# A change to a kernel

A Trainium2 kernel in Tile. Each change is traced through the code before it is run; then its result is given, and at the end why.

## The inputs

From the reference program:

~~~python
D_MODEL = 1024
BATCH = 1
SEQ = 1024
DEPTH = 1
GRID_W = 64
CTX_LEN = 256
S5_WIDTH = 512
S5_GROUP_CH = 16
S5_GROUPS = S5_WIDTH // S5_GROUP_CH
S5_STATE = 64
DT_MIN = 1e-3
DT_MAX = 1e-1
CONV_WIDTH = 512
CONV_K = 3
N_EXPERT_GROUPS = 4
EXPERTS_PER_GROUP = 8
N_EXPERTS = N_EXPERT_GROUPS * EXPERTS_PER_GROUP
EXPERT_FF = 512
TOP_K_IN_GROUP = 2
EXPERT_BLOCK = 128
IN_PROJ_WIDTH = S5_WIDTH + 3 * CONV_WIDTH + 2 * D_MODEL
ALPHA = (2.0 * DEPTH) ** 0.25
BETA = (8.0 * DEPTH) ** -0.25
LN_EPS = 1e-6
POS_BASE = 10000.0
kernel_name = 'hybrid_s5_shortconv_hmoe_prefix_block'
~~~

The reference program's inputs, by name, type and shape:

~~~text
x: float32 [1, 1024, 1024]
c: float32 [1, 1024]
ctx: float32 [1, 256, 1024]
c_ctx: float32 [1024]
w_ada: float32 [1, 1024, 6144]
b_ada: float32 [1, 6144]
w_in: float32 [1, 1024, 4096]
s5_log_dt_f: float32 [1, 32]
s5_a_re_f: float32 [1, 32, 64]
s5_a_im_f: float32 [1, 32, 64]
s5_b_re_f: float32 [1, 32, 64, 16]
s5_b_im_f: float32 [1, 32, 64, 16]
s5_c_re_f: float32 [1, 32, 16, 64]
s5_c_im_f: float32 [1, 32, 16, 64]
s5_log_dt_b: float32 [1, 32]
s5_a_re_b: float32 [1, 32, 64]
s5_a_im_b: float32 [1, 32, 64]
s5_b_re_b: float32 [1, 32, 64, 16]
s5_b_im_b: float32 [1, 32, 64, 16]
s5_c_re_b: float32 [1, 32, 16, 64]
s5_c_im_b: float32 [1, 32, 16, 64]
s5_d: float32 [1, 32, 16]
s5_w_glu_val: float32 [1, 512, 1024]
s5_w_glu_gate: float32 [1, 512, 1024]
conv_w: float32 [1, 3, 512]
conv_w_out: float32 [1, 512, 1024]
w_o: float32 [1, 1024, 1024]
ln1_g: float32 [1, 1024]
ln1_b: float32 [1, 1024]
router_w_group: float32 [1, 1024, 4]
router_b_group: float32 [1, 4]
router_w_expert: float32 [1, 1024, 32]
router_b_expert: float32 [1, 32]
exp_w_gate: float32 [1, 32, 1024, 512]
exp_w_up: float32 [1, 32, 1024, 512]
exp_w_down: float32 [1, 32, 512, 1024]
ln2_g: float32 [1, 1024]
ln2_b: float32 [1, 1024]
~~~

## The kernel

This version passes the check below. Parts that the changes do not touch are left out, as marked.

~~~python
import math
from itertools import count
from contextlib import ExitStack
import concourse.bass as bass
import concourse.tile as tile
from concourse import mybir
from concourse.masks import make_identity
from concourse._compat import with_exitstack
F32 = mybir.dt.float32
F32R = mybir.dt.float32r
BF16 = mybir.dt.bfloat16
I32 = mybir.dt.int32
# ... lines 13 to 17 left out
P = 128
T = 1024
D = 1024
NT = T // P
NK = D // P
NE = 32
FF = 512
NPAIR = 16
CH = 8
NJ = T // CH
NJC = 32
ALPHA = 2.0 ** 0.25
EPS = 1e-6
SLOTS = 128
NB = 8
# ... lines 33 to 43 left out
def block_kernel(ctx: ExitStack, tc: tile.TileContext, I, out):
    nc = tc.nc
    V, S, G, PE = nc.vector, nc.scalar, nc.gpsimd, nc.tensor
    def pool(stack, name, bufs=1, **kw):
        return stack.enter_context(tc.tile_pool(name=name, bufs=bufs, reuse_waits="tile", **kw))
    const = pool(ctx, "const")
    scratch = pool(ctx, "scratch", space=DRAM)
    ld = nc.sync.dma_start
    def dram(name, shape, dtype=F32):
        return scratch.tile(shape, dtype, tag=name, name=name)
    def sb(pl, name, shape, dtype=F32, **kw):
        return pl.tile(shape, dtype, tag=kw.pop("tag", name), name=name, **kw)
    xs_d = dram("xs_d", [NT, P, D])
    x1_d = dram("x1_d", [NT, P, D])
    h2_d = dram("h2_d", [T, D])
    y_d = dram("y_d", [2 * T, D])
# ... lines 60 to 65 left out
    ident = sb(const, "ident", [P, P])
# ... lines 67 to 69 left out
    neghalf = sb(const, "neghalf", [P, 1])
# ... lines 71 to 76 left out
    def split(hi, lo, src, eng=None):
        S.activation(hi, src, AF.Copy)
        (eng or V).tensor_tensor(lo, src, hi.bitcast(F32), op=ALU.subtract)
    def mm3(ps, a, b, first, last):
        PE.matmul(ps, a[0], b[0], start=first, stop=False)
        PE.matmul(ps, a[0], b[1], start=False, stop=False)
        PE.matmul(ps, a[1], b[0], start=False, stop=last)
    def ln_stats(pl, src):
        st = sb(pl, "st", [P, 2, 6])
        V.bn_stats(st[:, 0, :], src[:, 0:512])
        V.bn_stats(st[:, 1, :], src[:, 512:1024])
        mv = sb(pl, "mv", [P, 2])
        V.bn_aggr(mv, st)
        ve = sb(pl, "ve", [P, 1])
        V.tensor_scalar(ve, mv[:, 1:2], EPS, None, op0=ALU.add)
        rs = sb(pl, "rs", [P, 1])
        G.tensor_tensor(rs, ve, neghalf, op=ALU.pow)
        return mv[:, 0:1], rs
# ... lines 95 to 118 left out
        are, aim = sa[:, 0:2, :], sa[:, 2:4, :]
# ... lines 120 to 149 left out
        V.tensor_scalar(kk, th, INV2PI, MAGIC, op0=ALU.mult, op1=ALU.add)
        yield
        V.tensor_scalar(kk, kk, MAGIC, None, op0=ALU.subtract)
# ... lines 153 to 156 left out
        V.tensor_scalar(th, th, 0.5, None, op0=ALU.mult)
# ... lines 158 to 170 left out
        V.scalar_tensor_tensor(t1, sn, 1.0, th, op0=ALU.add, op1=ALU.mult)
        yield
        V.tensor_scalar(cs, cs, 1.0, None, op0=ALU.add)
        yield
        V.scalar_tensor_tensor(sn, t1, 2.0, cs, op0=ALU.mult, op1=ALU.mult)
# ... lines 176 to 292 left out
    def ada_sum(d):
        for v in range(2):
            PE.matmul(mt_ps[:, 2 * GN + d, v:v + 1], ACC[d][:, v], ones, start=True, stop=True)
    ACC = []
    PP = {}
    def pos_pe(x):
        if x < len(SEQ) and type(SEQ[x]) is int:
            PP[x] = sb(ps1, "pp", [P, 512])
            PE.matmul(PP[x], sel[:, SEQ[x], :], cemb, start=True, stop=True)
    def pos_pool(x):
        if x < len(SEQ) and type(SEQ[x]) is int:
            G.tensor_tensor(XT[x][:, 0:512], XT[x][:, 0:512], posr, op=ALU.add)
    def ln_a(x):
# ... lines 306 to 311 left out
        MR[x] = ln_stats(lp, xt)
    def ln_n(x):
        if x < len(SEQ):
            XN[x] = sb(lp, "xn", [P, D], bufs=3)
            V.tensor_scalar(XN[x], XT.pop(x), *MR.pop(x), op0=ALU.subtract, op1=ALU.mult)
    TM = {}
    def ln_t(x):
# ... lines 319 to 322 left out
        which = 0 if type(k) is int else 1
        for q in range(2):
            pt = sb(ps1, "tp", [P, 4, P], bufs=3)
            for z in range(4):
                PE.transpose(pt[:, z, :], xn[:, (4 * q + z) * P:(4 * q + z + 1) * P], ident)
            TM[x, q] = sb(lp, "tm", [P, 4, P], bufs=3)
            for z in range(4):
                c = 4 * q + z
                S.activation(TM[x, q][:, z, :], pt[:, z, :], AF.Identity,
                             scale=modT[:, 8 + c, which:which + 1], bias=modT[:, c, which:which + 1])
    def ln_h(x, q, eng):
# ... lines 334 to 336 left out
        off = k * P if type(k) is int else CO + k[1] * P
# ... lines 338 to 340 left out
        eng.tensor_tensor(b, tm, a.bitcast(F32), op=ALU.subtract)
# ... lines 342 to 345 left out
    def gemm_x(i):
# ... lines 347 to 349 left out
        S.activation(uj[:, :, i, :], pu.rearrange("p (g c) -> p g c", c=16), AF.Copy)
    UT, UC = {}, {}
    def ctx_gemm(m):
        pu = sb(ps1, "pu", [P, 512], bufs=2)
        for k in range(NK):
            mm3(pu[:, 0:256], (wuh[:, k, m * P:(m + 1) * P], wul[:, k, m * P:(m + 1) * P]),
                (hh[:, k, CO:T], hl[:, k, CO:T]), k == 0, k == NK - 1)
        UT[m] = sb(lp, "ut", [P, 256])
        S.activation(UT[m], pu[:, 0:256], AF.Copy)
    def ctx_t1(m):
        UC[m] = sb(ep, "ucj", [NJC, 8, CH, 16], bufs=2)
        for q in range(2):
            pt = sb(ps1, "tp", [P, 4, P], bufs=3)
            for z in range(4):
                s_ = 4 * q + z
                PE.transpose(pt[0:NJC, z, :], UT[m][:, s_ * NJC:(s_ + 1) * NJC], ident)
            V.tensor_copy(UC[m][:, :, 4 * q:4 * q + 4, :].rearrange("p g s c -> p s g c"),
                          pt[0:NJC].rearrange("p s (g c) -> p s g c", c=16))
    def ctx_t2(m):
        pt = sb(ps1, "tp", [P, 512], bufs=3)
        for z in range(8):
            PE.transpose(pt[:, z * NJC:(z + 1) * NJC], UC[m][:, z].rearrange("p s c -> p (s c)"), ident[0:NJC, 0:NJC])
# ... lines 372 to 378 left out
    def load_unit(i):
        if i < len(UNITS):
            UW[i] = sb(rawq, "raw", [P, NK, P])
            ld(UW[i], I["w_r"][COL[UNITS[i][0]] + UNITS[i][1]])
# ... lines 383 to 386 left out
    CO = T - 2 * P
# ... lines 388 to 391 left out
    def weave2(*gens):
        live = list(gens)
        while live:
            for g in list(live):
                if next(g, live) is live:
                    live.remove(g)
    load_g(0)
    ld(sa, I["s5_a"])
    load_d(0)
    load_g(1)
    ld(bT, I["b_adaT"])
    ld(posr, I["posr"])
    ld(cemb, I["cemb"])
    ld(sel, I["sel"])
# ... lines 406 to 416 left out
    ld(sbm, I["s5_b"])
    load_x(2)
    def take(g, n):
        for _ in range(n):
            if next(g, MARK) is MARK:
# ... lines 422 to 444 left out
    bTb = bT.unsqueeze(2).to_broadcast([P, 16, 2])
# ... lines 446 to 449 left out
    hp = pool(ph1, "hT", side="right")
    hh = sb(hp, "hh", [P, NK, T], F32R)
    hl = sb(hp, "hl", [P, NK, T], F32R)
# ... lines 453 to 468 left out
    for x, k in enumerate(SEQ):
# ... lines 470 to 473 left out
        if type(k) is int:
# ... lines 475 to 484 left out
        for _ in take(small, 1 if x < 7 else 18 if x == 7 else 3):
            pass
        if k == 6:
            se.close()
            gp = ExitStack()
            rawq = pool(gp, "rawq", 4, side="right")
            wq = pool(gp, "wq", 2, side="right")
# ... lines 492 to 495 left out
    sgp = pool(gp, "sgp", 3, side="right")
    acp = pool(gp, "acp", 1, side="right")
# ... lines 498 to 511 left out
    def post(i, n, pg):
        kind, m = UNITS[i]
        c = slice(n * 512, (n + 1) * 512)
        if kind == "m":
            sg = sb(sgp, "sg", [P, 512])
            S.activation(sg, pg, AF.Sigmoid)
            later(sig_d[m, :, c], sg)
        elif kind == "z":
            if n == 0:
                CV[m] = [sb(*((cvp, "z"), (cvp, "z"), (s5c, "uch"), (s5c, "ucl"))[m], [P, T])]
            S.activation(CV[m][0][:, c], pg, AF.Copy)
        elif kind == "c":
            v = CV[m][0]
            V.tensor_mul(v[:, c], pg, v[:, c])
            if n:
                ac = sb(acp, "ac", [P, T])
                CV[m].append(ac)
                w0, w1, w2 = (cw[:, q, m:m + 1] for q in range(3))
                S.activation(ac, v, AF.Copy, scale=w1)
                L = T - P
                def edge(t_, t0):
                    return t_[:, t0 * P:(t0 + 1) * P].rearrange("p (r j) -> p r j", j=8)
                a0, a7, v0, v7 = edge(ac, 0), edge(ac, 7), edge(v, 0), edge(v, 7)
                for o, a, b in ((ac[:, P:T], v[:, 0:L], w0), (ac[:, 0:L], v[:, P:T], w2),
# ... lines 536 to 543 left out
    def later(dst, src):
        DF.append((dst, src))
# ... lines 546 to 549 left out
    def half(before=(), after=()):
# ... lines 551 to 557 left out
        for f in before:
            next(f, None)
        pg = half_mm(i, n)
        post(i, n, pg)
        for f in after:
            next(f, None)
# ... lines 564 to 567 left out
    ld(scm, I["s5_c"])
    dm = sb(sp, "dm", [32, NPAIR])
    ld(dm, I["s5_d"])
    eye = sb(sp, "eye", [32, 16])
    ld(eye, I["eye"])
    ncim = sb(sp, "ncim", [P, 2, NPAIR, 16])
    QN = 4
    full = [P, QN, CH, 16]
# ... lines 576 to 579 left out
    def cmul(eng, n, q, tab, d, lo, a, b, c_, d_, op_re, op_im):
        sl = slice(QN * q, QN * q + QN)
        def pw(r):
            return tab[:, d, r, sl, lo:lo + CH].unsqueeze(3).to_broadcast(full)
        def mt(ap):
            return ap[:, sl].unsqueeze(2).to_broadcast(full)
        re, im = (sb(sp, f"c{n}{z}", full, bufs=2 - n) for z in "ri")
        x, y = (sb(sp, f"c{n}{z}", full) for z in "xy")
# ... lines 588 to 594 left out
    def prep_v(q, d):
        tab, lo = (pd, 1) if d == 0 else (pa, 0)
        br, bi = bb[:, 0, d], bb[:, 1, d]
        vv = cmul(V, 0, q, tab, d, lo, br, bi, bi, br, ALU.subtract, ALU.add)
        yield
        svh, svl = sb(sp, "svh", [P, 8, 2, 64], F32R), sb(sp, "svl", [P, 8, 2, 64], F32R)
        for r in range(2):
            pt = sb(pst, "t", [P, 4, P])
            for z in range(4):
                PE.transpose(pt[:, z, :], vv[r][:, z].rearrange("p a b -> p (a b)"), ident)
            split(svh[:, :, r], svl[:, :, r], pt.rearrange("p z (g n) -> p (z g) n", g=2))
        for n, s_ in enumerate((svh, svl)):
            later(w_d[q][n, :, :, d * P:(d + 1) * P].rearrange("g s n -> s g n"),
                  s_.bitcast(F32).rearrange("p g r n -> p g (r n)"))
    def prep_r(q):
        kk = sb(sk, "kk", [32, QN, 17, 16])
        sl = slice(QN * q, QN * q + QN)
# ... lines 612 to 615 left out
        V.tensor_tensor(dd, dm[:, sl].unsqueeze(2).to_broadcast([32, QN, 16]),
                        eye.unsqueeze(1).to_broadcast([32, QN, 16]), op=ALU.mult)
        rr = []
        for d in range(2):
            tab, lo = (pa, 1) if d == 0 else (pd, 0)
            cr, ci, ni = scm[:, d], scm[:, 2 + d], ncim[:, d]
            rr.append(cmul(G if d else V, d, q, tab, d, lo, cr, ci, ni, cr, ALU.subtract, ALU.subtract))
        yield
        for d in range(2):
            if d == 0:
                k0 = sb(pst, "t", [P, 512])[0:32, 0:QN * 16].rearrange("p (a b) -> p a b", a=QN)
                for z in range(QN):
                    for n, (d_, r) in enumerate(((0, 0), (0, 1), (1, 0), (1, 1))):
                        PE.matmul(k0[:, z, :], bpd[d_][:, r, z, :], (scm[:, d_] if r == 0 else ncim[:, d_])[:, QN * q + z, :],
# ... lines 630 to 632 left out
            for z in range(4):
                for r in range(2):
                    PE.matmul(pk[0:32, z, :], bpd[d][:, r, z, :],
                              rr[d][r][:, z].rearrange("p a b -> p (a b)"), start=(r == 0), stop=(r == 1))
            dst = kk[:, :, 9:17, :] if d == 0 else kk[:, :, 0:8, :]
            S.activation(dst, pk[0:32].rearrange("p a (t c) -> p a t c", t=CH), AF.Copy)
            rh, rl = (sb(sk, f"r{x}", [P, QN, 2, P], F32R) for x in "hl")
            for r in range(2):
                split(rh[:, :, r], rl[:, :, r], rr[d][r].rearrange("p q a b -> p q (a b)"), G if r else V)
            for n, s_ in enumerate((rh, rl)):
# ... lines 643 to 647 left out
        for n, s_ in enumerate((kh, kl)):
# ... lines 649 to 655 left out
    def ada_to(raw, pl):
        AR["raw"], AR["pl"] = raw, pl
    BR = {}
    def ada_rest(q):
        w = sb(*AR["raw"], [P, NK, P])
        ld(w, I["w_ada"][16 + q])
        yield
        if q % 2 == 0:
            BR[0] = sb(AR["pl"], "br", [1, 2 * P])
            ld(BR[0], I["b_ada"][0:1, 2048 + q * P:2048 + (q + 2) * P])
# ... lines 666 to 674 left out
        PE.matmul(pb[0:1, 0:P], ones, acc, start=True, stop=True)
        c = slice((q % 2) * P, (q % 2 + 1) * P)
# ... lines 677 to 681 left out
    def ada_start():
        g_ = next(aq, None)
        if g_ is not None:
            AQ.append(g_)
            next(g_)
    def ada_slot(more):
        if AC:
            next(AC.pop(0), None)
        if AQ:
            AC.append(AQ.pop(0))
            next(AC[0])
        if more:
            ada_start()
    AC = []
    ada_to((rawq, "raw"), acp)
    HP = 20
    before, after = [[] for _ in range(HP + 8)], [[] for _ in range(HP + 8)]
    for q in range(4):
        v0, v1, r = prep_v(q, 0), prep_v(q, 1), prep_r(q)
        b = 4 * q
        before[b].append(v0)
        before[b + 1].append(v1)
        after[b + 1].append(v0)
        before[b + 2].append(r)
        after[b + 2].append(v1)
        after[b + 3].append(r)
        after[b + 4].append(r)
        before[b + 6 if q < 3 else b + 5].append(r)
        if q < 3:
            after[b + 8].append(prep_m(q))
# ... lines 712 to 730 left out
    def in_a(pr, pt):
        for h in range(2):
            g = 2 * pr + h
            PE.transpose(pt[:, h * P:(h + 1) * P], uj[:, g].rearrange("p s c -> p (s c)"), ident)
# ... lines 735 to 737 left out
    def in_b(pr):
# ... lines 739 to 744 left out
        for h in range(2):
            pv = sb(pst, "t", [P, 512])
            mm3(pv[:, 0:384], (uh[:, h, :], ul[:, h, :]), (wh[:, h, :], wl[:, h, :]), True, True)
            pvs.append(pv)
# ... lines 749 to 752 left out
        for h in range(2):
            S.activation(vj[:, :, h, :], pvs[h][:, 0:256].rearrange("p (a b) -> p a b", a=4), AF.Copy)
# ... lines 755 to 757 left out
    def in_c(pr, pt):
# ... lines 759 to 761 left out
        for dr in range(4):
            PE.transpose(pv[:, dr, :], vj[:, dr].rearrange("p a b -> p (a b)"), ident)
        for dr in range(4):
            PE.transpose(pc[:, dr, :], vjc[:, dr].rearrange("p a b -> p (a b)"), ident[0:NJC, 0:NJC])
        for d in range(2):
            for src, dst, n in ((pv, vs, NJ), (pc, vc, NJC)):
                s_ = src[:, 2 * d:2 * d + 2, :]
                o_ = dst[:, 1:n + 1, :].rearrange("p j (d r q) -> p d r q j", d=2, r=2)[:, d, :, pr, :]
                if n == NJ:
                    S.activation(o_, s_ if d == 0 else s_[:, :, ::-1], AF.Copy)
                else:
                    V.tensor_copy(o_, s_ if d == 0 else s_[:, :, ::-1])
    def scan_step(buf, i):
        cur, new = (buf[:, i + x, :].rearrange("p (d r q) -> p d r q", d=2, r=2) for x in range(2))
        t = [sb(s5w, f"sa{d}", [P, 2, 2, NPAIR], bufs=2) for d in range(2)]
        for d in range(2):
            V.tensor_tensor(t[d], cur[:, d].unsqueeze(2).to_broadcast([P, 2, 2, NPAIR]), kc[:, d], op=ALU.mult)
# ... lines 779 to 784 left out
    for j in range(-2, NPAIR):
        if j == 0:
            next(prep_m(3))
# ... lines 788 to 810 left out
    def steps(n):
        for _ in range(n):
            next(sc_, None)
# ... lines 814 to 826 left out
    def ro_w(pr):
        if pr < NPAIR:
            for h in range(2):
                s_ = slice(64 * h, 64 * h + 64)
# ... lines 831 to 841 left out
    def ro_b(pr):
        r = rpad[pr % 2]
        sh_, sl_ = RS.pop(pr)
        py = sb(pst, "t", [P, 512])[:, 0:256]
        for dr in range(4):
            mm3(py, (sh_[:, dr, :], sl_[:, dr, :]), (r[:, 0, dr, :], r[:, 1, dr, :]), dr == 0, dr == 3)
        yv = uj[:, 2 * pr:2 * pr + 2].rearrange("p g s c -> p (g s c)")
        V.tensor_add(yv, yv, py)
        ro_w(pr + 2)
        if pr % 4 == 3:
            m = pr // 4
            S.activation(ys[:, m].rearrange("p t (g c) -> p t g c", c=16),
# ... lines 854 to 857 left out
    for pr in range(2):
        next(ro_a(pr))
    for j in range(12):
        flush()
        if j:
            next(ro_a(j + 1))
        if j % 2 == 0:
            half()
        next(ro_b(j))
# ... lines 867 to 873 left out
    gt = pool(gts, "gt", 2, side="right")
    ph4 = ExitStack()
    ga = pool(ph4, "ga", 3, side="right")
    yp = pool(ph4, "ya", side="right")
    yh, yl = sb(yp, "yh", [P, 4, T], F32R), sb(yp, "yl", [P, 4, T], F32R)
    gw = pool(ph4, "gw", 2, side="right")
    vp = pool(ph4, "va", side="right")
    vh, vl = sb(vp, "vh", [P, 4, T], F32R), sb(vp, "vl", [P, 4, T], F32R)
    gw2 = pool(ph4, "gw2", 2, side="right")
    pgs = ExitStack()
    psA = pool(pgs, "psA", 2, space=PSUM)
    def ya_t(m):
        for q in range(2):
            pt = sb(pst, "t", [P, 4, P])
            for z in range(4):
                PE.transpose(pt[:, z, :], ys[:, m, 4 * q + z, :], ident)
# ... lines 890 to 892 left out
    def glu_load(m, xs=(1, 2, 0)):
        for x in xs if m < NK else ():
            GR[m, x] = sb(ga, "gr", [P, 4, P])
            ld(GR[m, x], I[WN[x]][m])
# ... lines 897 to 903 left out
    def vb_split(i, eng):
        m, c = i // 2, slice((i % 2) * 512, (i % 2 + 1) * 512)
        split(vh[:, m, c], vl[:, m, c], GR.pop(("v", i)), eng)
    def sig_load(m, n):
        if m < NK:
            SG[m, n] = sb(gt, "sga", [P, 512]), sb(gt, "sgb", [P, 512])
            for t_, r in zip(SG[m, n], (m, 8 + m)):
                ld(t_, sig_d[r, :, n * 512:(n + 1) * 512])
    def glu_mm(m, n, x, ks=range(4)):
# ... lines 913 to 916 left out
        c = slice(n * 512, (n + 1) * 512)
        for k in ks:
            mm3(PS[m, n, x], (a[:, k, :], b[:, k, :]), (rh[:, k, c], rl[:, k, c]), k == 0, k == 3)
    def glu_post(m, n):
# ... lines 921 to 923 left out
        S.activation(sgm, pg, AF.Sigmoid)
        G.tensor_tensor(sgm, sgm, sga, op=ALU.mult)
# ... lines 926 to 932 left out
    next(ro_a(13))
    ya_t(0)
    next(ro_b(12))
    next(ro_a(14))
# ... lines 937 to 939 left out
    next(ro_b(13))
    next(ro_a(15))
# ... lines 942 to 946 left out
    next(ro_b(14))
    next(ro_b(15))
# ... lines 949 to 960 left out
    vb_load(7)
    vb_split(5, G)
    glu_load(0, (0,))
    vb_split(6, V)
    vb_split(7, G)
    for n in range(2):
        glu_mm(0, n, 2)
    glu_split(0, (0,), V)
    for n in range(2):
        sig_load(0, n)
    glu_load(1)
    ro.close()
    mid.close()
    late = pool(ctx, "late")
    g2 = sb(late, "g2b", [P, D])
    tbf = sb(late, "tbf", [P, 2, NE, 3])
    tbi = sb(late, "tbi", [P, 2, NE, 3], I32)
# ... lines 978 to 983 stand in the diff
    iota = sb(late, "iota", [P, 2 * P])
    iotab = sb(late, "iotab", [P, 2 * P], BF16)
    bigp = pool(ctx, "big", NT)
    MG = [sb(bigp, "raw", [P, 2, NK, P], F32R) for _ in range(NT)]
    ld(g2, mod_d[0].partition_broadcast(P))
    gxs = ExitStack()
    gx = pool(gxs, "gx", 2, side="right")
    ada_to((gx, "aw"), gx)
    for m in range(NK):
        glu_split(m + 1)
        glu_load(m + 2)
        if m == 7:
            for n in range(2):
                glu_mm(m, n, 0)
        for n in range(2):
            for x in range(3):
                if (m, n, x) not in PS:
# ... lines 1001 to 1011 left out
    xgs = [sb(gpool, "xg0", [P, D])]
    hip, lop = pool(ctx, "hi", NK), pool(ctx, "lo", NK)
    ph5 = ExitStack()
    o2 = pool(ph5, "o2", 2, side="right")
    op = pool(ph5, "wo", side="right")
    q1 = pool(ph5, "rq", side="right")
    def granule(dtype=F32R, x=0):
        a, b = (hip, lop) if x < NK else (hi2, lo2)
        return sb(a, "hi", [P, D], dtype), sb(b, "lo", [P, D], dtype)
    OW, WO = [], []
    for i in range(NK):
        OW.append(sb(lop, "lo", [P, D]) if i < 4 else sb(o2, ("tt", "x1")[i % 2], [P, D]))
        ld(OW[i], I["w_o"][i])
        if i == 3:
            flush()
    def wo_make(i, e1, e2):
        e1.tensor_tensor(OW[i], OW[i], g2, op=ALU.mult)
        WO.append(granule())
# ... lines 1030 to 1037 left out
        wo_make(i, G if i in (3, 6) else V, G if i == 4 else V)
    lg = sb(q1, "lg", [P, NT, 36])
    NX = 3
    G.memset(xgs[0], 0.0)
# ... lines 1042 to 1048 left out
    ld(l1g, I["ln1_g"].partition_broadcast(P))
    ld(l1b, I["ln1_b"].partition_broadcast(P))
    bc = {}
    for n, nm in ((1, "sh2"), (2, "sc2")):
        bc[nm] = sb(op, nm, [P, D])
        ld(bc[nm], mod_d[n].partition_broadcast(P))
    V.tensor_scalar(bc["sc2"], bc["sc2"], 1.0, None, op0=ALU.add)
    rw = sb(op, "rw", [P, NK, 36])
    ld(rw, I["w_rt"])
    rb = sb(op, "rb", [P, 36])
    ld(rb, I["b_rt"].partition_broadcast(P))
    ii = sb(o2, "ht", [P, NK, P], bufs=1)[:, 0:2].rearrange("p a b -> p (a b)").bitcast(I32)
    G.iota(ii, [[1, 2 * P]], base=0, channel_multiplier=0)
    V.tensor_copy(iota, ii)
    V.tensor_copy(iotab, ii)
    i128 = sb(q1, "i128", [P, 8])
    V.tensor_scalar(i128, iota[:, 0:8], -BIG, None, op0=ALU.add)
    io8 = iota[:, 0:8]
    pid = sb(q1, "pid", [P, 1], I32)
    G.iota(pid, [[0, 1]], base=0, channel_multiplier=1)
# ... lines 1069 to 1071 left out
    V.tensor_scalar(lt, iota[:, 0:P], pidf, None, op0=ALU.is_gt)
    onb = sb(q1, "onb", [P, P], BF16)
    V.memset(onb, 1.0)
    mb = sb(q1, "mb", [P, NT, NE], BF16)
    V.tensor_scalar(vals[:, :, :, 0].rearrange("p a b -> p (a b)"), pidf.to_broadcast([P, 2 * NT]), 1.0, None, op0=ALU.add)
    V.tensor_copy(vals[:, :, :, 1], iota[:, 0:NT].unsqueeze(2).to_broadcast([P, NT, 2]))
    V.tensor_copy(vals[:, :, :, 2], iota[:, 0:2].unsqueeze(1).to_broadcast([P, NT, 2]))
    def pick(pl, i, eng=V):
        rr = sb(pl, "rr", [P, 2, 6, NE], BF16, bufs=3)
        return rr, eng.tensor_tensor(rr, k2[:, i].unsqueeze(2).to_broadcast([P, 2, 6, NE]),
                                   vals[:, i].unsqueeze(3).to_broadcast([P, 2, 6, NE]), op=ALU.mult)
    def place(pl, i, b0, rr, ps, hold=None):
        oa = sb(pl, "oa", [P, 2, 2 * P], BF16, bufs=3)
        if b0:
            yield V.scalar_tensor_tensor(oa, iota.unsqueeze(1).to_broadcast([P, 2, 2 * P]), float(SLOTS * b0),
                                         rank[:, i].unsqueeze(2).to_broadcast([P, 2, 2 * P]), op0=ALU.add, op1=ALU.is_equal)
        else:
            for x in range(2):
                yield V.tensor_scalar(oa[:, x], iotab, rank[:, i, x:x + 1], None, op0=ALU.is_equal)
        if hold is not None:
            hold.append((i, oa, rr))
        else:
            place_pe(i, oa, rr, ps)
    def place_pe(i, oa, rr, ps):
        for x in range(2):
            for b in range(2):
                PE.matmul(ps[b], oa[:, x, b * P:(b + 1) * P], rr[:, x].rearrange("p f e -> p (f e)"),
                          start=(i == 0 and x == 0 and b == 0), stop=(i == NT - 1 and x == 1 and b == 1))
    def decode(pl, ps, out, ints):
        us = []
        for b in range(2):
            v = ps[b].rearrange("p (f e) -> p f e", f=6)
            u = sb(pl, f"u{b}", [P, 6, NE], bufs=1) if pl else sb(gt, "sgm", [P, 6, NE])
            us.append(u)
            V.tensor_copy(u[:, 0:2], v[:, 0:2])
            V.scalar_tensor_tensor(u[:, 0], u[:, 1], float(P), u[:, 0], op0=ALU.mult, op1=ALU.add)
            for dst in (out, ints)[::-1] if ints is not None else (out,):
                V.tensor_scalar(dst[:, b, :, 0], u[:, 0], -1.0, None, op0=ALU.add)
            yield
        for b, u in enumerate(us):
            V.tensor_copy(u[:, 2:6], ps[b].rearrange("p (f e) -> p f e", f=6)[:, 2:6])
            V.scalar_tensor_tensor(u[:, 2], u[:, 2], float(T), u[:, 0], op0=ALU.mult, op1=ALU.add)
            for dst in (out, ints) if ints is not None else (out,):
                V.tensor_scalar(dst[:, b, :, 1], u[:, 2], -1.0, None, op0=ALU.add)
            V.tensor_tensor(u[:, 3], u[:, 3], u[:, 4], op=ALU.add)
            V.tensor_tensor(out[:, b, :, 2], u[:, 3], u[:, 5], op=ALU.add)
# ... lines 1118 to 1121 left out
    def route(i0, n):
        def t(name, *w):
            return sb(q1, name, [P, 4] + list(w))[:, 0:n]
        def bro(ap, w):
            return ap.to_broadcast([P, n, w])
        def first_max(src, w, mx, oh):
            io = i128[:, 0:w].unsqueeze(1).to_broadcast([P, n, w])
            tmp, idx = t(f"tmp{w}", w), t(f"idx{w}", 1)
            yield V.tensor_reduce(mx, src, axis=AX.X, op=ALU.max)
            yield V.tensor_tensor(tmp, src, bro(mx, w), op=ALU.is_equal)
            yield V.scalar_tensor_tensor(tmp, tmp, -BIG, io8[:, 0:w].unsqueeze(1).to_broadcast([P, n, w]), op0=ALU.mult, op1=ALU.add)
            yield V.tensor_reduce(idx, tmp, axis=AX.X, op=ALU.min)
            yield V.tensor_tensor(oh, io, bro(idx, w), op=ALU.is_equal)
        ts = slice(i0, i0 + n)
# ... lines 1136 to 1138 left out
        k2r = sb(gt, "sgm", [P, n, 2, NE])
        es4 = k2r[:, :, 0, :].rearrange("p n (g e) -> p n g e", g=4)
        es, e2 = t("es", 8), t("e2", 8)
        yield V.tensor_tensor(es4, el.rearrange("p n (g e) -> p n g e", g=4), go.unsqueeze(3).to_broadcast([P, n, 4, 8]), op=ALU.mult)
# ... lines 1143 to 1146 left out
        for x, o_ in enumerate((o1, o2_)):
            yield V.tensor_tensor(k2[:, ts, x].rearrange("p n (g e) -> p n g e", g=4), go.unsqueeze(3).to_broadcast([P, n, 4, 8]),
                                  o_.unsqueeze(2).to_broadcast([P, n, 4, 8]), op=ALU.mult)
        yield V.tensor_tensor(mb[:, ts], k2[:, ts, 0], k2[:, ts, 1], op=ALU.add)
        pr = misc[:, 128:128 + 4 * NE].rearrange("p (n e) -> p n e", e=NE)
        ge, w1, w2, rs = t("ge", 4), t("w1", 2), t("w2", 2), t("rs", 1)
        yield V.tensor_tensor(ge, gl, bro(gm, 4), op=ALU.subtract)
        yield V.tensor_tensor(w1[:, :, 0:1], m2, m1, op=ALU.subtract)
        S.activation(ge, ge, AF.Exp)
        S.activation(w1[:, :, 1:2], w1[:, :, 0:1], AF.Exp)
        yield STOP
        for i in range(n):
            for j in range(i0 + i):
                PE.matmul(pr[:, i, :], onb, mb[:, j, :], start=(j == 0), stop=False)
            PE.matmul(pr[:, i, :], lt, mb[:, i0 + i, :], start=(i0 + i == 0), stop=True)
        yield STOP
        yield V.memset(w1[:, :, 0:1], 1.0)
        yield V.tensor_reduce(rs, w1, axis=AX.X, op=ALU.add)
        gs = t("gs", 1)
        yield V.tensor_reduce(gs, ge, axis=AX.X, op=ALU.add)
        yield V.tensor_tensor(rs, rs, gs, op=ALU.mult)
        yield V.reciprocal(rs, rs)
        yield V.tensor_tensor(w1, w1, bro(rs, 2), op=ALU.mult)
        yield V.tensor_copy(vals[:, ts, :, 3], w1)
        yield V.tensor_tensor(w2, w1, vals[:, ts, :, 3], op=ALU.subtract)
        yield V.tensor_copy(vals[:, ts, :, 4], w2)
        yield V.tensor_tensor(vals[:, ts, :, 5], w2, vals[:, ts, :, 4], op=ALU.subtract)
        yield V.tensor_tensor(k2r, k2[:, ts], pr[:, 0:n].unsqueeze(2).to_broadcast([P, n, 2, NE]), op=ALU.mult)
        yield V.tensor_reduce(rank[:, ts], k2r, axis=AX.X, op=ALU.add)
    def tables(i0, n, eng, hold=None):
        for i in range(i0, i0 + n):
            rr, op_ = pick(q1, i, eng)
            yield op_
            yield from place(q1, i, 0, rr, tabp, hold)
    def affine(dst, src, mu, rs, gain, bias, eng):
        V.scalar_tensor_tensor(dst, src, mu, gain, op0=ALU.subtract, op1=ALU.mult)
        if eng is V:
            V.scalar_tensor_tensor(dst, dst, rs, bias, op0=ALU.mult, op1=ALU.add)
        else:
            S.activation(dst, dst, AF.Copy, scale=rs)
            G.tensor_tensor(dst, dst, bias, op=ALU.add)
    def gemm_o(i, mid=()):
        mid = dict(mid)
        pm = [sb(ps5, f"pm{n}", [P, 512], bufs=2) for n in range(2)]
        for k, n in [(k, n) for k in range(NK) for n in range(2)] if i < NT - 1 else [(k, n) for n in range(2) for k in range(NK)]:
# ... lines 1192 to 1196 left out
    def stats(src, out, st=None, fill=()):
        if st is None:
            st = sb(o2, "st", [P, 2, 6], bufs=4)
            for n in range(2):
                V.bn_stats(st[:, n, :], src[:, n * 512:(n + 1) * 512])
                yield
        mv = sb(o2, "mv", [P, 2], bufs=4)
        V.bn_aggr(mv, st)
        yield
        ve = sb(o2, "ve", [P, 1], bufs=4)
        V.tensor_scalar(ve, mv[:, 1:2], EPS, None, op0=ALU.add)
        yield
        rs = sb(o2, "rs", [P, 1], bufs=4)
        G.tensor_tensor(rs, ve, neghalf, op=ALU.pow)
        for _ in range(4):
            next(fill, None) if fill else None
        out.extend((mv[:, 0:1], rs))
    def affine_h(dst, src, mu, rs, gain, bias):
        a, b = slice(0, 640), slice(640, 1024)
        for c in (b, a):
            V.scalar_tensor_tensor(dst[:, c], src[:, c], mu, gain[:, c], op0=ALU.subtract, op1=ALU.mult)
        S.activation(dst[:, b], dst[:, b], AF.Copy, scale=rs)
        G.tensor_tensor(dst[:, b], dst[:, b], bias[:, b], op=ALU.add)
        V.scalar_tensor_tensor(dst[:, a], dst[:, a], rs, bias[:, a], op0=ALU.mult, op1=ALU.add)
    def stage_a(i, fill=()):
        pm = PM.pop(i)
        xa = XA_.pop(i)
        tt = sb(o2, "tt", [P, D])
        for n in range(2):
            c = slice(n * 512, (n + 1) * 512)
            V.scalar_tensor_tensor(tt[:, c], xa[n], ALPHA, pm[n], op0=ALU.mult, op1=ALU.add)
            yield
        o = []
        yield from stats(tt, o, fill=fill)
# ... lines 1231 to 1233 left out
        ld(x1_d[i], X1[i])
    def stage_b(i, fill=()):
        x1 = X1.pop(i)
        o = []
        yield from stats(x1, o, fill=fill)
        h2 = H2[i] = sb(o2, "h2", [P, D])
        if i < 6:
            affine(h2, x1, *o, bc["sc2"], bc["sh2"], G)
# ... lines 1242 to 1245 left out
    def stage_ab(i, fill):
        pm = PM.pop(i)
        xa = XA_.pop(i)
        tt = sb(o2, "tt", [P, D])
        st = sb(o2, "st", [P, 2, 6], bufs=4)
        for n in range(2):
            c = slice(n * 512, (n + 1) * 512)
            V.scalar_tensor_tensor(tt[:, c], xa[n], ALPHA, pm[n], op0=ALU.mult, op1=ALU.add)
            V.bn_stats(st[:, n, :], tt[:, c])
        o = []
        x1 = sb(o2, "x1", [P, D])
        for _ in stats(tt, o, st, fill):
            pass
# ... lines 1259 to 1261 left out
        ld(x1_d[i], x1)
        o = []
        for _ in stats(x1, o, fill=fill):
            pass
# ... lines 1266 to 1268 left out
    HT = {}
    def stage_c1(i):
        ht = HT[i] = sb(o2, "ht", [P, NK, P], bufs=1)
        h2 = H2.pop(i)
        for q in range(2):
            pt = sb(ps5, "tp", [P, 4, P], bufs=2)
            for z in range(4):
                PE.transpose(pt[:, z, :], h2[:, (4 * q + z) * P:(4 * q + z + 1) * P], ident)
            S.activation(ht[:, 4 * q:4 * q + 4], pt, AF.Copy)
    def stage_c2(i):
        ht = HT.pop(i)
        pl = PL[i] = misc[:, 36 * (i % 3):36 * (i % 3) + 36]
        for k in range(NK):
            PE.matmul(pl, ht[:, k, :], rw[:, k, :], start=(k == 0), stop=(k == NK - 1))
    def logits(i, pl):
        V.tensor_add(lg[:, i, :], pl, rb)
        yield
    def weave(main, side, lead=0):
        for _ in range(lead):
            next(main, None)
        live = [main, side]
        while live:
            for g in list(live):
                if next(g, live) is live:
                    live.remove(g)
    POOL_LO = ((1, 1), (3, 1), (4, 1), (5, 1))
    RAW = {}
    seq = [8 * (x % 4) + x // 4 for x in range(NE)]
    order = []
# ... lines 1298 to 1308 stand in the diff
    def first_hi(x):
        i, n = divmod(x, 2)
        GR.append(granule())
        S.activation(GR[x][0], RAW[0, i][:, n * D:(n + 1) * D], AF.Copy)
    def first_lo(x, eng):
        i, n = divmod(x, 2)
        eng.tensor_tensor(GR[x][1], RAW[0, i][:, n * D:(n + 1) * D], GR[x][0].bitcast(F32), op=ALU.subtract)
        SP[0, i, n] = GR[x]
    def gather(xg, e, b):
        if e < NE:
            G.indirect_dma_start(out=xg, out_offset=None, in_=h2_d,
                                 in_offset=bass.IndirectOffsetOnAxis(ap=tbi[:, b, seq[e], 0:1], axis=0),
                                 bounds_check=T - 1, oob_is_err=False)
    PM = {}
    none = iter(())
    PL = {}
    def until_stop(g):
        for x in g:
            if x is STOP:
                return
            yield x
    def run(g):
        for _ in g:
            pass
# ... lines 1333 to 1339 left out
    held = []
# ... lines 1341 to 1344 left out
    for s in range(NT):
        if s + 1 < NT:
            load_xa(s + 1)
        if s == 2:
            ld(g2, mod_d[3].partition_broadcast(P))
# ... lines 1350 to 1359 left out
        if s >= 1:
            m.append(stage_a(s - 1, fill))
        if s >= 2:
            m.append(logits(s - 2, PL[s - 2]))
        if s >= 1:
            m.append(stage_b(s - 1, fill))
# ... lines 1366 to 1378 left out
    place_held()
    run(until_stop(r1))
    for x in range(5, 8):
        first_hi(x)
    take_lo(range(3), G)
    weave2(until_stop(r2), chain(tables(3, 1, G, held), r1))
    run(until_stop(r2))
    place_held()
    take_lo((3,), G)
    weave2(tables(4, 3, G), r2)
    run(tables(7, 1, G))
    dec = decode(None, tabp, tbf, tbi)
    next(dec)
    gather(xgs[0], 0, 0)
    run(dec)
    pc = misc[:, 128:128 + NE]
    for i in range(NT):
        PE.matmul(pc, onb, mb[:, i, :], start=(i == 0), stop=(i == NT - 1))
# ... lines 1397 to 1402 stand in the diff
    V.tensor_tensor(nbp[:, 0:NE - 1], nbs[:, 0:NE - 1], nbs[:, 1:NE], op=ALU.max)
    ph5.close()
    gts.close()
    mo = ExitStack()
    psm = pool(mo, "psm", space=PSUM)
    xgp = pool(mo, "xg", side="right")
    ws_ = ExitStack()
    wk = pool(ws_, "wk", side="right")
    hi2, lo2 = pool(mo, "hi2", 2), pool(mo, "lo2", 2)
    xos = [sb(xgp, f"xo{i}", [P, D]) for i in range(2)]
    xgs += [sb(xgp, f"xg{i}", [P, D]) for i in range(1, NX)]
    def spl(e, i, parts=(0, 1), refill=True):
        if e >= NE:
            return
        for n in parts:
            a, b = granule(x=next(gi) % (NK + 2))
            split(a, b, RAW[e, i][:, n * D:(n + 1) * D], G if (i, n) in POOL_LO else V)
            SP[e, i, n] = (a, b)
# ... lines 1421 to 1424 left out
    def piece(e, i, k, n):
        z, w = n * k // D, n * k % D
        return tuple(t_[:, w:w + n] for t_ in SP[e, i, z])
    def xhalf(xg, q, nm="x"):
        x = q if nm == "x" else 0
        xh, xl = sb(wk, f"{nm}h{x}", [P, 4, P], F32R), sb(wk, f"{nm}l{x}", [P, 4, P], F32R)
        pt = sb(psm, "tp", [P, 4, P], bufs=2)
        for z in range(4):
            PE.transpose(pt[:, z, :], xg[:, (4 * q + z) * P:(4 * q + z + 1) * P], ident)
# ... lines 1434 to 1436 left out
        for z in range(4):
            mm3(ps_, (xs[0][:, z, :], xs[1][:, z, :]), piece(e, 2 * q + o, z, FF), q == 0 and z == 0, q == 1 and z == 3)
    def act(pgu, nm="sg"):
        sg = sb(wk, nm, [P, FF])
        S.activation(sg, pgu[0], AF.Silu)
        V.tensor_mul(sg, sg, pgu[1])
        return sg
    def hsplit(hf, a="hh", b="hl"):
        a, b = sb(wk, a, [P, 4, P], F32R), sb(wk, b, [P, 4, P], F32R)
        pt = sb(psm, "tp", [P, 4, P], bufs=2)
        for k in range(4):
            PE.transpose(pt[:, k, :], hf[:, k * P:(k + 1) * P], ident)
        split(a, b, pt)
        return a, b
    def down(e, hs, py):
        for k in range(4):
            w = piece(e, 4 + k // 2, k % 2, D)
# ... lines 1454 to 1464 stand in the diff
        xs = xhalf(xos[e % 2], q, "o")
# ... lines 1466 to 1472 stand in the diff
        V.tensor_copy(sh[:, 0:NB - 3], full[:, 3:NB, seq[e], :])
        V.tensor_copy(full[:, 2:NB - 1, seq[e], :], sh[:, 0:NB - 3])
        gather(xos[0], e, 1)
        def tr(src, nm, n):
            o = sb(wk, nm, [P, 4, P])
            pt = sb(psm, "tp", [P, 4, P], bufs=2)
            for z in range(4):
                PE.transpose(pt[:, z, :], src[:, (4 * n + z) * P:(4 * n + z + 1) * P], ident)
            S.activation(o, pt, AF.Copy)
            return o
        for q in range(2):
            xt = tr(xos[0], "xf", q)
            for o in range(2):
                for z in range(4):
                    PE.matmul(banks[o], xt[:, z, :], wf[2 * (2 * q + o) + z // 2][:, (z % 2) * FF:(z % 2 + 1) * FF],
                              start=(q == 0 and z == 0), stop=(q == 1 and z == 3))
# ... lines 1489 to 1497 stand in the diff
            NBV[e] = load_nb(e)
        return NBV[e]
# ... lines 1500 to 1506 stand in the diff
    XB = xhalf(xgs[0], 1)
    for e in range(1, NX):
        G.memset(xgs[e], 0.0)
        gather(xgs[e], e, 0)
    for o in range(2):
        part(0, 0, o, XA, GU[0][o])
    for x in xos:
        G.memset(x, 0.0)
    take_lo((4, 5), V)
    for e in range(2):
        nb = get_nb(e)
        with tc.If(nb > 1):
# ... lines 1519 to 1530 stand in the diff
            XA = xhalf(xgs[(e + 1) % NX], 0)
        part(e, 1, 1, XB, A[1])
        spl(e + 1, 1)
        with tc.If(get_nb(e) > 1):
            over(e, 1, B)
            sgo = act(B, "so")
        sg = act(A)
        spl(e, 4)
        if nxt:
            part(e + 1, 0, 0, XA, B[0])
        hs = hsplit(sg)
        if e + 2 < NE:
# ... lines 1543 to 1548 stand in the diff
            part(e + 1, 0, 1, XA, B[1])
        with tc.If((load_pair(e) if nxt else get_nb(e)) > 1):
            with tc.If(get_nb(e) > 1):
                h_ = hsplit(sgo, "oh0", "ol0")
                banks = [sb(psm, "tp", [P, 512], bufs=2) for _ in range(2)]
                down(e, h_, banks)
                emit(banks, e, 1)
            if nxt:
                with tc.If(get_nb(e + 1) > 1):
                    over(e + 1, 0, A)
# ... lines 1559 to 1605 stand in the diff
    f = {k: np.asarray(v) for k, v in inputs.items()}
    c = np.ascontiguousarray
    o = {}
    o["x"] = c(f["x"][0].reshape(NJ, CH, D).transpose(1, 0, 2))
    o["ctx"] = c(f["ctx"][0].reshape(NJC, CH, D).transpose(1, 0, 2).reshape(2, P, D))
    o["cvec"] = c(np.stack([f["c"][0].reshape(NK, P), f["c_ctx"].reshape(NK, P)], -1).transpose(1, 0, 2))
    o["w_ada"] = c(f["w_ada"][0].reshape(NK, P, 48, P).transpose(2, 1, 0, 3))
    o["b_ada"] = c(f["b_ada"])
    o["b_adaT"] = c(f["b_ada"][0, :2048].reshape(16, P).T)
    w = f["w_in"][0]
    o["w_u"] = c(w[:, :512].reshape(4, 2, P, 512).transpose(0, 2, 1, 3))
    o["w_r"] = c(w[:, 512:].reshape(NK, P, 28, P).transpose(2, 1, 0, 3))
    def hn(a):
        return a.reshape((NPAIR, P) + a.shape[2:]).swapaxes(0, 1)
    a = []
    for nm in ("s5_a_re", "s5_a_im"):
        a += [hn(f[f"{nm}_{d}"][0]) for d in "fb"]
    a += [hn(np.repeat(f[f"s5_log_dt_{d}"][0][:, None], 64, 1)) for d in "fb"]
    o["s5_a"] = c(np.stack(a, 1))
    o["s5_b"] = c(np.stack([hn(f[f"s5_b_{r}_{d}"][0]) for r in ("re", "im") for d in "fb"], 1))
    o["s5_c"] = c(np.stack([hn(f[f"s5_c_{r}_{d}"][0].transpose(0, 2, 1)) for r in ("re", "im") for d in "fb"], 1))
    o["s5_d"] = c(f["s5_d"][0].reshape(NPAIR, 32).T)
# ... lines 1628 to 1631 left out
    for n in ("ln1_g", "ln1_b", "ln2_g", "ln2_b"):
# ... lines 1633 to 1635 left out
    ex = np.empty((NE, 6, P, 2048), f["exp_w_gate"].dtype)
    for x, n in enumerate(("exp_w_gate", "exp_w_up")):
        ex[:, x:4:2] = f[n][0].reshape(NE, 2, 4, P, FF).transpose(0, 1, 3, 2, 4).reshape(NE, 2, P, 2048)
    ex[:, 4:6] = f["exp_w_down"][0].reshape(NE, 2, 2, P, D).transpose(0, 1, 3, 2, 4).reshape(NE, 2, P, 2048)
    o["w_exp"] = ex
# ... lines 1641 to 1652 left out
def _build(nc, arrays):
    I = {n: nc.dram_tensor(f"in_{n}", a.shape, mybir.dt.from_np(a.dtype), kind="ExternalInput").ap()
         for n, a in arrays.items()}
    out = nc.dram_tensor("out_0", (NT, P, D), F32, kind="ExternalOutput").ap()
    with tile.TileContext(nc) as tc:
        block_kernel(tc, I, out)
def kernel(**inputs):
# ... lines 1660 to 1667 left out
    return np.ascontiguousarray(o.transpose(1, 0, 2)).reshape(1, T, D)
~~~

## The check

Each version is built for the chip and then run in the instruction-level simulator with its race detector on. The run must end, and the outputs must be finite and agree with the reference within bounds. A version can fail by a data race, a semaphore race, a deadlock, NaN or inf, wrong values, a read of memory that it has not written, or a refusal by the build. The simulator fills memory that was never written with NaN and refuses most reads of bytes that still belong to an earlier tile. Tile gives a tile its slot at its first write; tiles of one tag take their slots in the order in which the code first writes them, while other ready work may be reordered; a deadlock over slots is found when the kernel is built. The race detector takes semaphore waits and drains, with what follows from them, as order. Queue order serves between TensorE's matmuls and transposes, except in the row-tile case below; on another engine it does not order a compute instruction's write after an earlier compute instruction's read, whatever the distance. It also counts as data races, when nothing orders them, two engines on one PSUM bank and 32-partition quadrant, reads included; two matmuls from different row tiles of one tiling mode into one bank and quadrant; and two Pool instructions in which different Q7 cores both read or both write the same 16 partitions, the cores being counted from each operand's start partition. A wait on an engine's compute instruction covers its earlier compute instructions. Most reads of SBUF or PSUM bytes last written under another tensor's name are refused, padding included.

## Change 1, to the kernel above

~~~diff
--- before.py
+++ after.py
@@ -978,6 +978,7 @@
     nbi = sb(late, "nbi", [P, NE], I32)
     nbm = sb(late, "nbm", [P, 1], I32)
     nbp = sb(late, "nbp", [P, NE], I32)
+    nbr = sb(late, "nbr", [P, 1], I32)
     rank = sb(late, "rank", [P, NT, 2])
     k2 = sb(late, "k2", [P, NT, 2, NE], BF16)
     vals = sb(late, "vals", [P, NT, 2, 6], BF16)
@@ -1298,11 +1299,20 @@
     for e in range(NE + 1):
         order += [(e, 0), (e, 1), (e - 1, 4), (e - 1, 5), (e, 2), (e, 3)]
     ahead = iter([x for x in order if 0 <= x[0] < NE])
+    XL = []
     def dma_w():
         x = next(ahead, None)
         if x is not None:
             RAW[x] = sb(bigp, "raw", [P, 2 * D])
             ld(RAW[x], I["w_exp"][seq[x[0]], x[1]])
+        elif len(XL) < 5:
+            t_ = sb(bigp, "raw", [P, 2, D])
+            if len(XL) < 4:
+                ld(t_, x1_d[2 * len(XL):2 * len(XL) + 2].rearrange("t p d -> p t d"))
+            else:
+                ld(t_[:, 0], I["ln2_g"].partition_broadcast(P))
+                ld(t_[:, 1], I["ln2_b"].partition_broadcast(P))
+            XL.append(t_)
     GR = []
     SP = {}
     gi = count(NK)
@@ -1397,6 +1407,8 @@
     V.tensor_scalar(nbi, pc, 127.0, None, op0=ALU.add)
     V.tensor_scalar(nbi, nbi, 7, None, op0=ALU.logical_shift_right)
     V.tensor_reduce(nbm, nbi, axis=AX.X, op=ALU.max)
+    V.tensor_scalar(nbr, nbm, -1.0, None, op0=ALU.add)
+    V.tensor_tensor(nbr, nbr, nbi[:, seq[NE - 1]:seq[NE - 1] + 1], op=ALU.max)
     by_seq = nbi.rearrange("p (g m) -> p m g", g=4)
     nbs = sb(q1, "nbs", [P, NE], I32)
     V.tensor_copy(nbs.rearrange("p (m g) -> p m g", g=4), by_seq)
@@ -1454,11 +1466,15 @@
             for n in range(2):
                 c = slice(n * 512, (n + 1) * 512)
                 mm3(py[n], (hs[0][:, k, :], hs[1][:, k, :]), (w[0][:, c], w[1][:, c]), k == 0, k == 3)
-    def emit(py, e, b):
+    def weigh(py, e, b):
         yt = sb(wk, "yt", [P, D])
         for n in range(2):
             c = slice(n * 512, (n + 1) * 512)
             V.scalar_tensor_tensor(yt[:, c], py[n], tbf[:, b, seq[e], 2:3], g2[:, c], op0=ALU.mult, op1=ALU.mult)
+        return yt
+    def emit(py, e, b):
+        scatter(weigh(py, e, b), e, b)
+    def scatter(yt, e, b):
         G.indirect_dma_start(out=y_d, out_offset=bass.IndirectOffsetOnAxis(ap=tbi[:, b, seq[e], 1:2], axis=0),
                              in_=yt, in_offset=None, bounds_check=2 * T - 1, oob_is_err=False)
     def over(e, q, banks):
@@ -1466,7 +1482,7 @@
         for o in range(2):
             part(e, q, o, xs, banks[o])
     full = xgs[0][:, 0:NB * NE * 3].rearrange("p (b e f) -> p b e f", b=NB, e=NE)
-    def more(e, banks):
+    def more(e, banks, banks2):
         sh = sb(wk, "shift", [P, NB - 2, 3])
         V.tensor_copy(tbf[:, 1, seq[e], :], full[:, 2, seq[e], :])
         V.tensor_copy(tbi[:, 1, seq[e], :], full[:, 2, seq[e], :])
@@ -1489,9 +1505,9 @@
         ht = tr(act(banks, "so"), "xf", 0)
         for k in range(4):
             for n in range(2):
-                PE.matmul(ybank[n], ht[:, k, :], wf[8 + k][:, n * 512:(n + 1) * 512],
+                PE.matmul(banks2[n], ht[:, k, :], wf[8 + k][:, n * 512:(n + 1) * 512],
                           start=(k == 0), stop=(k == 3))
-        emit(ybank, e, 1)
+        emit(banks2, e, 1)
     NBV = {}
     def get_nb(e):
         if e not in NBV:
@@ -1500,7 +1516,7 @@
     def load_pair(e):
         return nc.values_load(nbp[0:1, e:e + 1], min_val=0, max_val=NB)
     def load_nb(e):
-        return nc.values_load(nbi[0:1, seq[e]:seq[e] + 1] if e >= 0 else nbm[0:1, :], min_val=0, max_val=NB)
+        return nc.values_load(nbi[0:1, seq[e]:seq[e] + 1] if type(e) is int else e[0:1, :], min_val=0, max_val=NB)
     GU = [[sb(psm, f"{x}{i}", [P, FF]) for x in "gu"] for i in range(2)]
     ybank = [sb(psm, f"y{n}", [P, 512]) for n in range(2)]
     XA = xhalf(xgs[0], 0)
@@ -1519,12 +1535,32 @@
             gather(xos[e], e, 1)
     take_lo((6, 7), G)
     gather(xgs[0], NX, 0)
+    zt = sb(wk, "yt", [P, D])
+    G.memset(zt, 0.0)
+    scatter(zt, NE - 1, 0)
     nb = get_nb(0)
     with tc.If(nb > 1):
         over(0, 0, GU[1])
     spl(1, 0)
+    YT = []
+    def y_load(i):
+        for n, y in enumerate(YT[i]):
+            ld(y, y_d[n * T + i * P:n * T + (i + 1) * P, :])
+    def y_raw():
+        y = sb(bigp, "raw", [P, 2, D])
+        YT.append((y[:, 0], y[:, 1]))
     for e in range(NE):
         nxt = e + 1 < NE
+        if not nxt:
+            nby = load_nb(nbr)
+            y_raw()
+            with tc.If(nby < 2):
+                y_load(0)
+            tk = sb(wk, "tk", [P, NT])
+            V.scalar_tensor_tensor(tk, iota[:, 0:NT], -float(P), tbf[:, 0, seq[e], 0:1].to_broadcast([P, NT]), op0=ALU.mult, op1=ALU.add)
+            oh = xgs[2]
+            for i in range(NT):
+                V.tensor_scalar(oh[:, i * P:(i + 1) * P], iota[:, 0:P], tk[:, i:i + 1], None, op0=ALU.is_equal)
         A, B = GU[e % 2], GU[(e + 1) % 2]
         part(e, 1, 0, XB, A[0])
         if nxt:
@@ -1543,6 +1579,14 @@
             with tc.If(get_nb(e + 2) > 1):
                 gather(xos[e % 2], e + 2, 1)
         spl(e, 5)
+        if not nxt:
+            for _ in range(2):
+                y_raw()
+            for _ in range(3, NT):
+                YT.append(granule(F32, next(gi) % (NK + 2)))
+            with tc.If(nby < 2):
+                for i in range(1, NT):
+                    y_load(i)
         if nxt:
             XB = xhalf(xgs[(e + 1) % NX], 1)
             gather(xgs[(e + 1) % NX], e + 1 + NX, 0)
@@ -1559,47 +1603,73 @@
         down(e, hs, ybank)
         spl(e + 1, 2)
         spl(e + 1, 3)
-        emit(ybank, e, 0)
+        if nxt:
+            emit(ybank, e, 0)
         spl(e + 2, 0)
-    XL = []
-    for i in range(4):
-        XL.append(sb(bigp, "raw", [P, 2, D]))
-        ld(XL[i], x1_d[2 * i:2 * i + 2].rearrange("t p d -> p t d"))
-    l2 = sb(bigp, "raw", [P, 2, D])
-    ld(l2[:, 0], I["ln2_g"].partition_broadcast(P))
-    ld(l2[:, 1], I["ln2_b"].partition_broadcast(P))
-    wf = sum([list(granule(F32)) for _ in range(6)], [])
-    nbx = load_nb(-1)
-    with tc.If(nbx > 2):
-        tp = [ybank[0][:, b * 192:(b + 1) * 192] for b in range(2)]
-        for b0 in range(2, NB, 2):
-            for i in range(NT):
-                rr, _ = pick(wk, i)
-                for _ in place(wk, i, b0, rr, tp):
+    wf = sum([list(y) for y in YT[2:]], [])
+    nbx = load_nb(nbm)
+    with tc.If(nby > 1):
+        with tc.If(nbx > 2):
+            tp = [GU[1][0][:, b * 192:(b + 1) * 192] for b in range(2)]
+            for b0 in range(2, NB, 2):
+                for i in range(NT):
+                    rr, _ = pick(wk, i)
+                    for _ in place(wk, i, b0, rr, tp):
+                        pass
+                for _ in decode(wk, tp, full[:, b0:b0 + 2], None):
                     pass
-            for _ in decode(wk, tp, full[:, b0:b0 + 2], None):
-                pass
-        for e in range(NE):
-            nb = load_nb(e)
-            with tc.If(nb > 2):
-                for i in range(12):
-                    ld(wf[i], I["w_exp"][seq[e], i // 2, :, (i % 2) * D:(i % 2 + 1) * D])
-                with tc.For_i(2, nb, 1):
-                    more(e, GU[0])
+            for e in range(NE):
+                nb = load_nb(e)
+                with tc.If(nb > 2):
+                    for i in range(12):
+                        ld(wf[i], I["w_exp"][seq[e], i // 2, :, (i % 2) * D:(i % 2 + 1) * D])
+                    with tc.For_i(2, nb, 1):
+                        more(e, GU[0], GU[1])
+        for i in range(NT):
+            y_load(i)
+    def y_add(i):
+        if i < NT:
+            G.tensor_tensor(YT[i][0], YT[i][0], YT[i][1], op=ALU.add)
+    def y_sum(i):
+        if i < NT:
+            V.scalar_tensor_tensor(XL[i // 2][:, i % 2], XL[i // 2][:, i % 2], ALPHA, YT[i][0], op0=ALU.mult, op1=ALU.add)
+    def y_pe(i):
+        if i < NT:
+            for n in range(2):
+                c = slice(n * 512, (n + 1) * 512)
+                PE.matmul(GU[i % 2][n], ident, XL[i // 2][:, i % 2, c], start=True, stop=False)
+                PE.matmul(GU[i % 2][n], oh[:, i * P:(i + 1) * P], yt[:, c], start=False, stop=True)
+    def bias(i):
+        x2 = YT[i][0]
+        G.tensor_tensor(x2, x2, XL[4][:, 1], op=ALU.add)
+        ld(out[i], x2)
+    for i in range(3):
+        y_add(i)
+    y_sum(0)
+    y_sum(1)
+    yt = weigh(ybank, NE - 1, 0)
+    y_pe(0)
+    y_pe(1)
+    for i in range(NT):
+        st = sb(wk, "st", [P, 2, 6], bufs=2)
+        for n in range(2):
+            V.bn_stats(st[:, n, :], GU[i % 2][n])
+        mv, ve, rs = sb(wk, "mv", [P, 2], bufs=2), sb(wk, "ve", [P, 1], bufs=2), sb(wk, "rs", [P, 1], bufs=2)
+        V.bn_aggr(mv, st)
+        V.tensor_scalar(ve, mv[:, 1:2], EPS, None, op0=ALU.add)
+        G.tensor_tensor(rs, ve, neghalf, op=ALU.pow)
+        y_sum(i + 2)
+        for n in range(2):
+            c = slice(n * 512, (n + 1) * 512)
+            V.scalar_tensor_tensor(YT[i][0][:, c], GU[i % 2][n], mv[:, 0:1], XL[4][:, 0, c], op0=ALU.subtract, op1=ALU.mult)
+        y_pe(i + 2)
+        S.activation(YT[i][0], YT[i][0], AF.Copy, scale=rs)
+        if i:
+            bias(i - 1)
+        y_add(i + 3)
+    bias(NT - 1)
     m1.close()
     ws_.close()
-    tl_ = pool(mo, "tail", 2, side="right")
-    for i in range(NT):
-        ys_ = granule(F32)
-        for n, y in enumerate(ys_):
-            ld(y, y_d[n * T + i * P:n * T + (i + 1) * P, :])
-        xa = XL[i // 2][:, i % 2]
-        ya, x2 = sb(tl_, "ya", [P, D]), sb(tl_, "x2", [P, D])
-        G.tensor_tensor(ya, ys_[0], ys_[1], op=ALU.add)
-        V.scalar_tensor_tensor(ya, xa, ALPHA, ya, op0=ALU.mult, op1=ALU.add)
-        mu, rs = ln_stats(tl_, ya)
-        affine(x2, ya, mu, rs, l2[:, 0], l2[:, 1], V)
-        S.dma_start(out[i], x2)
     mo.close()
 def _layout(inputs):
     import numpy as np
~~~

### Trace

1. The hunks, in diff order.
 - `nbr`: a [P,1] I32 tile in `late`.
 - `dma_w`: once the weights run out, it loads up to five "raw" tiles of `bigp`, four from `x1_d` and one with ln2 gain and bias.
 - `nbr` is computed as max(nbm - 1, nbi of the last expert).
 - `emit` is split into `weigh` and `scatter`.
 - `more` takes `banks2` in place of `ybank`.
 - `load_nb` accepts a tile.
 - `zt`, tag "yt", is zeroed and scattered to the rows of expert 31, block 0.
 - At e=31: `y_raw`, `y_load(0)`, `tk`, and a one-hot `oh` in `xgs[2]`.
 - After `spl(e, 5)` at e=31: two more raw tiles, five granules, loads 1 to 7.
 - The last block-0 `emit` is dropped.
 - The tail adds y in SBUF, forms the sum in `GU` by PE, then normalizes.

2. `nbr` arithmetic. nbm - 1.0 and max are on small int32 values, which the Vector engine's fp32 compute holds exactly (below 2^24, per the Trainium skill's VectorE page). The column `nbi[:, seq[31]:seq[31]+1]` is [P,1], like `nbr`. If nby < 2, then nbm <= 2 and expert 31 has at most one block. Otherwise `nby > 1`. The two conditions are complementary, so exactly one set of `y_load` runs.

3. Can an early `y_load` miss a scatter? With nby < 2, the blocks in existence are 0 and 1 of experts 0 to 30 and block 0 of 31. Block 1 of e is emitted in iteration e, inside `with tc.If(get_nb(e) > 1)`, and block 0 at its end; for e=30 both precede `y_load(0)` in the code. Block 0 of 31 stays in `ybank` and its rows of `y_d` hold the zeros of `scatter(zt, NE - 1, 0)`. With nb31=2, nby=2, and loads come after iteration 31's block-1 emit. With nbm=3, they come after `more`. Every row of `y_d` is written by a scatter before it is read, and `y_d` is a Tile tensor, so the read waits on the writes. Closed.

4. Raw slots, eight in `bigp`. The order of weights is (e,0),(e,1),(e-1,4),(e-1,5),(e,2),(e,3), and the splits run in the same order: in iteration 30, (31,1),(30,4),(30,5),(31,2),(31,3), with (31,0) at the end of iteration 29. At the top of e=31 only raw (31,4) and (31,5) remain unsplit. Five `XL` plus one `y_raw` plus those two is 8. The other two `y_raw` come after `spl(e, 4)` and `spl(e, 5)`, giving 5+3=8. Does this wait on itself? The freed slots depend on splits earlier in code, none of which reads a Y tile. The refill count stands in lines left out (1421 to 1424); with eight loads in flight and one refill per split, 8+190=198 calls against 192 weights give six spare calls, and five are used.

5. Granules. `next(gi) % (NK + 2)` walks a ring of 10 pairs. Expert 31's (31,0) to (31,3) take eight, then (31,4),(31,5) take four at k to k+3. The five YT take k+4 to k+8, which reuse the slots of k-6 to k-2, pieces of (31,1) to (31,3). Their last reads are `part(e, 1, 0/1, ...)` and `over(e, 1, B)`, both earlier in iteration 31. Live at most 4+5=9 of 10. No cycle. YT has 1+2+5=8 entries; `wf` from YT[2:] is 6*2=12 pieces of [P,1024], which is what `more` indexes (8+k up to 11).

6. Is `xgs[2]` free for `oh`? Expert 31 uses 31%3=1. Expert 29 used 29%3=2 and its halves were transposed in iterations 28 and 29. Gathers with e >= 32 do nothing, so nothing later writes it. `full` aliases `xgs[0]` only. `oh` is [P,1024]=8*128 columns, exact. The Vector writes come after the PE reads by a tracked dependency.

7. One-hot values. tk = -128*i + token. For an empty slot token = -1, giving -1, -129 and so on, none equal to iota 0..127. For token 300: i=2 gives 44, one match. The matmul gives out[t] = sum over slots p of oh[p,t]*yt[p], which is the scatter by token. A token occurs at most once per expert. Could an empty slot inject NaN? `xgs` were memset to 0 and later hold finite rows; the weight in `tbf` column 2 is 0, so yt is 0 there. Multiplying by 0 in `oh` is then also finite.

8. PSUM. `y_pe` writes `GU[i % 2][n]`, each 512 fp32, one bank: first matmul start=True, second start=False with stop=True, groups in separate banks. No foreign start falls between on the same bank. At e=31, A=GU[1] and B=GU[0]; `act(A)`, `act(B)` precede. `y_pe(i + 2)` follows bn_stats and the subtract that read the same banks, so tile dependencies order it; Vector against PE on one bank is serialized by Tile. `tp` and `banks2` now use GU[1], leaving `ybank` for `weigh`; two slices of 192 columns fit in 512, with a single start in that bank per round as before. `act(banks, "so")` reads GU[0] before GU[1] is written.

9. Operands. fp32 `ident` and `oh` as stationary, fp32 `XL` and `yt` as moving: one dtype, K=128. The subtract has one PSUM input, GU, and one SBUF, XL[4], legal by the Trainium skill's PSUM page (at most one PSUM tensor input). Pool touches YT, XL[4], rs, ve, neghalf: SBUF.

10. Loop order in the tail. y_add 0,1,2; y_sum 0,1; then at i=0 y_sum(2), y_add(3); i=1 y_sum(3), y_add(4); i=5 y_sum(7) after y_add(7) at i=4; i=6,7 skip. YT[i][0] is overwritten at i after y_sum(i) read it. `bias(i - 1)` follows the scale by rs of i-1. Result: (s-mu)*gain*rs + bias, as before. `yt` has one buffer, and no later tile of tag "yt" is made after the last weigh, so it lives to y_pe(7).

11. Tiles written first inside an If: YT's slot waits lie in the nby<2 branch, and the nby>1 branch writes again. Whether the waits are repeated there depends on Tile's handling of branches, which the printed lines do not show; the earlier `over` tiles are likewise first written inside Ifs, but are not rewritten in a sibling branch. This stays an open but small doubt. In either branch, the readers see written bytes.

12. Space: wk gains tk, st, mv, ve, rs, under 1 KiB, `late` 4 bytes plus padding; the tail pool is gone. The total cannot be formed from the printed lines. `m1.close()`, then `ws_.close()`, then `mo.close()` keep their order.

13. Weighing: slots, rows, banks and indices all add up, often exactly. The riskiest new access is the early read of `y_d` before expert 31 finishes, closed by the zero scatter together with the `nby < 2` guard and the PE add of `yt`. The forecast is a pass, with doubt left on branch-first slots and the unseen refill lines.

Verdict before the run: it passes the check (chance of passing: 76 in 100).

### Result

The version passed the check.

## Why change 1 passed

A near version deadlocked:

~~~text
DeadlockException: Deadlock detected!
Tile hi_19270 (needed by I-19280, BassTileConditionalBlock from kernel.py::1587) is waiting for a slot of tag 'hi' (without tag= or offset=, a tile's tag is its name) of pool 'hi' (bufs=8); only 4 of that tag's slots are held (by hi_19243, hi_19247, hi_19260, hi_19264), but this control-flow block can't start until as many are free as its body uses.
If the tiles on a line above must be live at the same time, raise bufs= for their tag or give some of them another tag.
  line 1735, in kernel: _build(nc, arrays)
  line 1727, in _build: with tile.TileContext(nc) as tc:
~~~

From that version to this one:

~~~diff
--- before.py
+++ after.py
@@ -1584,5 +1584,5 @@
                 y_raw()
             for _ in range(3, NT):
-                YT.append(granule(F32))
+                YT.append(granule(F32, next(gi) % (NK + 2)))
             with tc.If(nby < 2):
                 for i in range(1, NT):
~~~

The place most likely to break is where the five y granules are first written inside `with tc.If(nby < 2):`. The message gives the deciding rule, here for tiles first written inside the block and fewer than the tag's slots: a control-flow block cannot start until as many slots of a tag are free as its body uses.

`hi` has 8 slots. At that point `down(e, hs, ybank)` is still ahead and must read the four granules split from the last expert's pieces 4 and 5.

`gi = count(NK)` starts at 8. The `spl` calls draw 4 numbers for expert 0 and 12 for each of the other 31, so 376 in all. The last four are 380 to 383, or 0 to 3 modulo 10, all in `hi`.

In the near version `granule(F32)` uses the default `x=0`, so all five y tiles fall in `hi` as well. Five are needed and 8 - 4 = 4 are free. That matches the message: "only 4 of that tag's slots are held", and the block cannot start. Likely the four named holders are those pieces, whose release comes only with the later `down`.

In the passing version `next(gi) % (NK + 2)` gives 4, 5, 6, 7, 8. Four tiles go to `hi`, filling it exactly at 4 + 4 = 8, and the fifth goes to `hi2`, which has two slots. `lo` and `lo2` are counted the same way.

On a chip. No chip run of this version is shown, and a pass in the simulator leaves that open.

The trace in hindsight. The forecast was right. Step 5 decided it but summed both pools, "9 of 10", without the per-tag count: 4 held plus 4 in `hi`, 1 in `hi2`.

False in step 5: "(31,0) to (31,3) take eight, then" four. `spl` draws (30,4) and (30,5) between (31,1) and (31,2). Also "pieces of (31,1) to (31,3)": numbers 374 to 378 are (30,5), (31,2) and half of (31,3); (30,5) was last read in iteration 30.

False in step 6: "transposed in iterations 28 and 29". Both `xhalf` calls for expert 29 are in iteration 28.

Step 4's "8+190=198" rests on left-out lines; the printed `spl` calls number 188.

On step 11's slots: by the message the block itself "can't start until" the slots are free, a condition that is settled when the kernel is built. That does not answer its doubt on whether the waits are repeated in the other branch; the pass alone runs only the branch that its inputs take.

To carry over. When tiles from a rotating set of pools are first written inside a control-flow block, count free slots for each tag separately at the block's start, counting as held also tiles whose last reader has to stay behind the block, as under `tc.manual_schedule()`.
